# A change to a kernel

A Trainium2 kernel in raw Bass. Each change is traced through the code before it is run; then its result is given, and at the end why.

## The inputs

From the reference program:

~~~python
D_MODEL = 1024
BATCH = 1
SEQ = 512
DEPTH = 1
DEC_BATCH = 8
DEC_SEQ = 8
PAST_LEN = 1024
PAGE_SIZE = 128
GLA_HEADS = 4
GLA_DK = 64
GLA_DV = 128
GLA_GATE_RANK = 16
GLA_TAU = 16.0
GLA_CHUNK = 64
NSA_HEADS = 8
NSA_KV_HEADS = 2
NSA_GROUP = NSA_HEADS // NSA_KV_HEADS
NSA_HD = 64
CMP_LEN = 32
CMP_STRIDE = 16
SEL_BLOCK = 64
N_SEL = 8
WINDOW = 512
NSA_QBLOCK = 128
N_EXPERTS = 32
TOP_K = 4
D_EXPERT = 1024
SWIGLU_LIMIT = 7.0
SWIGLU_ALPHA = 1.702
MOE_BLOCK = 128
RMS_EPS = 1e-6
NEG_INF = -1e30
FORCE_SCORE = 1e4
GLA_QK_WIDTH = GLA_HEADS * GLA_DK
GLA_WIDTH = GLA_HEADS * GLA_DV
NSA_WIDTH = NSA_HEADS * NSA_HD
NSA_KV_WIDTH = 2 * NSA_KV_HEADS * NSA_HD
IN_SPLITS = (GLA_QK_WIDTH, GLA_QK_WIDTH, GLA_WIDTH, GLA_WIDTH, GLA_GATE_RANK,
             NSA_WIDTH, NSA_KV_WIDTH, NSA_KV_WIDTH, NSA_KV_WIDTH, 3 * NSA_HEADS)
D_IN = sum(IN_SPLITS)
MIX_WIDTH = GLA_WIDTH + NSA_WIDTH
kernel_name = "hymba_gla_nsa_moe_adaln_step"
~~~

The reference program's inputs, by name, type and shape:

~~~text
x_prompt: float32 [1, 512, 1024]
x_sample: float32 [8, 8, 1024]
c_prompt: float32 [1, 1024]
c_sample: float32 [8, 1024]
cache_cmp: float32 [1, 80, 128, 2, 2, 64]
cache_sel: float32 [1, 80, 128, 2, 2, 64]
state_win: float32 [1, 8, 512, 2, 2, 64]
state_gla: float32 [1, 8, 4, 64, 128]
page_table: int32 [8, 8]
w_ada: float32 [1, 1024, 6144]
b_ada: float32 [1, 6144]
g_mix: float32 [1, 1024]
g_ffn: float32 [1, 1024]
w_in: float32 [1, 1024, 2856]
w_a2: float32 [1, 16, 256]
b_a: float32 [1, 256]
g_gla: float32 [1, 128]
phi_pe: float32 [1, 2, 32, 64]
phi_w: float32 [1, 2, 2048, 64]
w_out: float32 [1, 1024, 1024]
w_router: float32 [1, 1024, 32]
b_router: float32 [1, 32]
w_gate: float32 [1, 32, 1024, 1024]
b_gate: float32 [1, 32, 1024]
w_up: float32 [1, 32, 1024, 1024]
b_up: float32 [1, 32, 1024]
w_down: float32 [1, 32, 1024, 1024]
b_down: float32 [1, 32, 1024]
g_final: float32 [1024]
~~~

## The kernel

This version passes the check below. Parts that the changes do not touch are left out, as marked.

~~~python
from contextlib import ExitStack
import numpy as np
import concourse.bass as bass
from concourse import mybir
F32 = mybir.dt.float32
F32R = mybir.dt.float32r
BF16 = mybir.dt.bfloat16
I32 = mybir.dt.int32
U32 = mybir.dt.uint32
ALU = mybir.AluOpType
ACT = mybir.ActivationFunctionType
AX = mybir.AxisListType
P = 128
D = 1024
KT = D // P
SEQ = 512
NSEQ, TS = 8, 8
NTOK = SEQ + NSEQ * TS
TILES = [(t * P, P) for t in range(SEQ // P)] + [(SEQ, NSEQ * TS)]
NT = len(TILES)
ST = NT - 1
PAST, PAGE = 1024, 128
GH, DK, DV, GRANK, CHUNK = 4, 64, 128, 16, 64
KVH, GRP, HD = 2, 4, 64
NE, TOPK, DE = 32, 4, 1024
# ... lines 26 to 30 left out
ARENA = 53200
# ... lines 32 to 37 left out
DIN = C_NG + 3 * KVH * GRP
# ... lines 39 to 41 left out
NCMP_P = SEQ // GAPS - 1
NCMP_S = PAST // GAPS - 1
# ... lines 44 to 84 left out
        self.nc, self.ctx, self.io = nc, ctx, io
        self.arena_at = (nc.sbuf_base + 31) // 32 * 32
        self.arena = ctx.enter_context(nc.sbuf_tensor("arena", [P, ARENA], F32))
        self.psum = ctx.enter_context(nc.psum_tensor("banks", [P, 8, 512], F32))
        self.top = 0
        self.sems, self.carried = [], []
    def sem(self, name, carry=False):
        s = self.nc.alloc_semaphore(name=name)
        (self.carried if carry else self.sems).append(s)
        return s
# ... lines 95 to 101 left out
    def named(self, name, at, words):
        return self.nc.alloc_sbuf_tensor_at(name, [P, words], F32, offset=self.arena_at + 4 * at)
    def take(self, words):
        at = self.top
        self.top += (words + 7) // 8 * 8
        return self.arena[:, at:at + words]
    def const(self, name):
        at, n = CONST_COLS[name]
        return self.consts[:, at:at + n]
class Stack:
    def __init__(self, core, at, end, tensor=None):
        self.tensor, self.at, self.end = core.arena if tensor is None else tensor, at, end
    def take(self, words):
        at = self.at
        self.at += (words + 7) // 8 * 8
        assert self.at <= self.end, (self.at, self.end)
        return self.tensor[:, at:at + words]
def linker(engine, sem, count=None):
    count = [0] if count is None else count
    def link(ins):
        count[0] += 1
        ins.then_inc(sem, 1)
        engine.wait_ge(sem, count[0])
    return link
# ... lines 126 to 137 left out
    own = Stack(core, core.z0, core.z0 + 2 * KT * CW)
    core.e1, core.e2, core.cum, core.kend = (own.take(2 * NTOK).rearrange("p (j n) -> p j n", j=2) for _ in range(4))
    core.dec = own.take(32).rearrange("p (j c) -> p j c", j=2)
    core.z_gla = own.at
def project(core):
    nc, io, ps = core.nc, core.io, core.psum
# ... lines 144 to 147 left out
    own = Stack(core, core.z0, ARENA)
    CH = KT * CW
# ... lines 150 to 165 left out
    gT, stat, ba, ggla = own.take(KT), own.take(2 * NT), own.take(2), own.take(DV)
# ... lines 167 to 189 left out
    s_const, s_c, s_x, s_b, s_g = (core.sem(n) for n in ("const_in", "c_in", "x_in", "b_ada_in", "g_mix_in"))
# ... lines 191 to 207 left out
    s_l, s_lg, s_cum, s_df = (core.sem(n) for n in ("softplus", "log_gate", "cum_ready", "to_end"))
    s_sig, s_gr, s_gate = (core.sem(n) for n in ("r_sigmoid", "r_gated", "gate_ready"))
    s_dve, s_act = core.sem("dve_p1"), core.sem("act_p1")
    core.s_const = s_const
    core.mod_d = nc.dram_tensor("modulation", [9, 6 * D], F32).ap()
    core.s_modout = core.sem("mod_out", carry=True)
    core.phi = core.arena[:, 0:2 * GAPS * P].rearrange("p (c l n) -> p c l n", c=2, l=GAPS)
    core.s_phi = core.sem("phi_in", carry=True)
# ... lines 216 to 618 left out
def gla(core):
    nc, io, ps = core.nc, core.io, core.psum
    proj, feat, mix = core.proj, core.feat, core.mix
    ident = core.const("ident")
    own = Stack(core, core.z_gla, core.z1 - 2 * DV - NSEQ * 2 * DV)
    CH = SEQ // CHUNK
# ... lines 625 to 627 left out
    kt = own.take(NT * 256).rearrange("p (t n) -> p t n", t=NT)
# ... lines 629 to 632 left out
    top = Stack(core, own.end, core.z1)
# ... lines 634 to 645 left out
    s_atp, s_att, s_u, s_s, s_o = (core.sem(n) for n in ("att_ps", "att_ready", "upd_ps", "state_ready", "o_ps"))
    s_kb, s_ub, s_dec, s_sb = (core.sem(n) for n in ("kb_ready", "updb_ps", "stateb_decayed", "stateb_ready"))
    s_osb, s_sq, s_ssq = (core.sem(n) for n in ("o_copied", "o_squared", "o_sumsq"))
    s_dve, s_act = core.sem("dve_p2"), core.sem("act_p2")
    core.s_kvout = core.sem("kv_stored", carry=True)
    core.n_kvout = 0
# ... lines 652 to 654 left out
    PAIRS = [(0, 2 * P), (2 * P, 2 * P), (SEQ, NTOK - SEQ)]
    def qk_ps(p, k):
        bank, at, n = (2 * p + k, 0, PAIRS[p][1]) if p < 2 else (7, 128 * k, PAIRS[p][1])
# ... lines 658 to 662 left out
    def att_at(t, e):
        bank, i = (e + 2 * (t // 2), t % 2) if t < ST else (4 + e, 0)
        n = TILES[t][1]
        return ps[0:n, bank, 256 * i:256 * i + 2 * n].rearrange("p (j n) -> p j n", j=2)
    def kt_at(t):
        bank, i = (6 + t // 2, t % 2) if t < ST else (4, 0)
        return ps[0:TILES[t][1], bank, 256 * i:256 * i + 256]
    def update_at(c):
        bank = (6 if c < CH // 2 else 0) + c % 2
        i = c % (CH // 2) // 2
        return ps[:, bank, 256 * i:256 * i + 256].rearrange("p (j v) -> p j v", j=2)
    def update_b_at(b):
        bank = (6 if b < NSEQ // 2 else 0) + b % (NSEQ // 2) // 2
        return ps[:, bank, 256 * (b % 2):256 * (b % 2) + 256].rearrange("p (j v) -> p j v", j=2)
    def out_at(t, e):
        bank, i = (2 + 2 * (t // 2) + e, t % 2) if t < ST else (4 + e, 0)
        return ps[0:TILES[t][1], bank, 256 * i:256 * i + 256].rearrange("p (j v) -> p j v", j=2)
    half = [slice(0, 64), slice(64, 128)]
    with nc.Block() as block:
# ... lines 682 to 868 left out
        def _(dve):
# ... lines 870 to 949 left out
            for i in range(2):
                bank = (6, 0)[i]
# ... lines 952 to 961 left out
    own = Stack(core, 0, core.z_consts)
    own.take(2 * GAPS * P)
    early = own.take(SLOTS // 2 * 512).rearrange("p (u n) -> p u n", u=SLOTS // 2)
    core.pages = [early[:, i, :] for i in range(SLOTS // 2)]
    core.pe_in = own.take(P)
    core.page_no = own.take(64).bitcast(I32)
    core.r4 = own.take(2 * GH * NT).rearrange("p (a t h) -> p a t h", a=2, t=NT)
    core.keep(core.s_phi)
    core.s_pageno = core.sem("page_numbers_in", carry=True)
    core.s_page = [[core.sem(f"page_in{i}_{u}", carry=True) for u in range(2)] for i in range(SLOTS)]
# ... lines 972 to 980 left out
    own = Stack(core, GQF * NTOK + 2 * SEQ // P * 256, GAF * NTOK, flat)
    core.identb, core.identx, core.causalx = (own.take(P // 2).bitcast(BF16) for _ in range(3))
    core.kzc = own.take(KVH * NCMP_P)
    own = Stack(core, GAF * NTOK + 2 * P, NF * NTOK, flat)
    core.maskb = own.take((P + 256 + 8 + 8 * NCMP_P) // 2).bitcast(BF16)
    core.qs = core.mix[:, ST, 512:1024].rearrange("p (b n) -> p b n", b=NSEQ)
def compress(core):
    nc, io, ps = core.nc, core.io, core.psum
    proj, ident = core.proj, core.const("ident")
    own = Stack(core, core.z0, core.z1)
    NB = NCMP_S
    core.kc = own.take((NSEQ + 1) * NB).rearrange("p (s n) -> p s n", n=NB)
    core.vc = own.take((NSEQ + 1) * P).rearrange("p (s n) -> p s n", n=P)
    kc, vc = core.kc, core.vc
    core.z_att = own.at
    phi, pe_in = core.phi, core.pe_in
    late = own.take(SLOTS // 2 * 512).rearrange("p (u n) -> p u n", u=SLOTS // 2)
    core.pages = pages = core.pages + [late[:, i, :] for i in range(SLOTS // 2)]
    HALF = NSEQ // 2
# ... lines 1000 to 1012 left out
    s_acc, s_part, s_whole, s_kc, s_vt = (core.sem(n) for n in ("sums_ps", "other_half_moved", "halves_added", "kc_ready", "vT_ready"))
    def evacuated(eng, n):
        eng.wait_ge(s_tra if n % 2 == 0 else s_trd, n // 2 + 1)
    def evacuate(eng, n, copy):
# ... lines 1017 to 1029 left out
        seqs, nb = (1, NCMP_P) if i == NSEQ else (HALF, NCMP_S)
# ... lines 1031 to 1035 left out
    s_norm, s_sq, s_ssq, s_ln, s_rs = (core.sem(n) for n in ("gla_normed", "gla_squared", "gla_sumsq", "gla_log", "gla_rstd"))
    r4, mix = core.r4, core.mix
    sq = own.take(2 * 512).rearrange("p (t d) -> p t d", t=2)
    with nc.Block() as block:
# ... lines 1040 to 1058 left out
        def _(pe):
            def turn(n):
# ... lines 1061 to 1076 left out
                else:
                    pe.wait_ge(s_vt, {0: 1, NSEQ: 2, HALF: 3}[i])
                    seqs, nb = (1, NCMP_P) if i == NSEQ else (HALF, NCMP_S)
# ... lines 1080 to 1104 left out
        def _(act):
# ... lines 1106 to 1116 left out
            def finish(half):
                for c, dst in enumerate((kc, vT)):
# ... lines 1119 to 1125 left out
                    if half == 0:
                        act.activation(dst[:, NSEQ, 0:NCMP_P], whole[:, 0, c, SUB_P:SUB_P + NCMP_P], ACT.Identity,
                                       bias=pe_bias).then_inc(s_vt if c else s_kc, 1)
# ... lines 1129 to 1209 left out
def past_buffers(core):
    core.z_past = core.z1 - 4 * PAST // PAGE * 256 - 64
    top = Stack(core, core.z_past, core.z1)
    core.table = top.take(64).bitcast(I32)
    core.sel = top.take(4 * PAST // PAGE * 256).rearrange("p (u k n) -> p u k n", u=4, k=PAST // PAGE)
    core.win = core.proj[:, 0:ST, 0:SEQ // P * 256].rearrange("p u (k n) -> p u k n", k=SEQ // P)
    core.s_table = core.sem("table2_in", carry=True)
    more = core.feat.rearrange("p i n -> p (i n)")[:, GQF * NTOK:GQF * NTOK + 2 * SEQ // P * 256]
    core.more_win = more.rearrange("p (u k n) -> p u k n", u=2, k=SEQ // P)
    core.s_sel = [core.sem(f"sel_in{i}", carry=True) for i in range(HELD)]
    core.s_win = [core.sem(f"old_win_in{i}", carry=True) for i in range(HELD)]
# ... lines 1221 to 1238 left out
def prompt_attention(core):
    nc, io, ps = core.nc, core.io, core.psum
    proj, feat, mix, ident, kc, vc = core.proj, core.feat, core.mix, core.const("ident"), core.kc, core.vc
    past_buffers(core)
    own = Stack(core, core.z_att, core.z_past)
    core.gates = own.take(NT * 24).rearrange("p (t n) -> p t n", t=NT)
    core.z_samp = own.at
# ... lines 1246 to 1257 left out
    SC = HD ** -0.5
# ... lines 1259 to 1267 left out
    s_dve = core.sem("dve_p4")
# ... lines 1269 to 1283 left out
    with nc.Block() as block:
# ... lines 1285 to 1300 left out
        def _(act):
# ... lines 1302 to 1305 left out
            def exp_cmp(u):
                act.wait_ge(s_mc, u + 1)
                for h in range(KVH):
                    last = act.activation(pc[:, u % 2, h, :], ps[:, BACK, CMP + h * NCMP_P:CMP + (h + 1) * NCMP_P], ACT.Exp,
                                          scale=SC, bias=mx[:, u % 2, h:h + 1], accum_out=su[:, u % 2, h:h + 1])
                last.then_inc(s_pc, 1)
            def exps(u, b):
                nk = keys_of(u)
                act.wait_ge(s_m[b], u + 1)
                for h in range(KVH):
                    i = 2 + 2 * b + h
                    last = act.activation(pp[:, u % 2, b, h, 0:nk], ps[:, 2 * b + h, 0:nk], ACT.Exp, scale=SC,
                                          bias=mx[:, u % 2, i:i + 1], accum_out=su[:, u % 2, i:i + 1])
# ... lines 1319 to 1393 left out
        def _(pe):
# ... lines 1395 to 1437 left out
            def values(u):
                if u >= 1:
                    pe.wait_ge(s_oc, u)
                nb = u // GRP + 1
# ... lines 1442 to 1487 left out
def sample_attention(core):
    nc, io, ps = core.nc, core.io, core.psum
    proj, feat, mix, ident, kc, vc = core.proj, core.feat, core.mix, core.const("ident"), core.kc, core.vc
    gates, identb, maskb = core.gates, core.identb, core.maskb
    own = Stack(core, core.z_samp, core.z1 - 4 * PAST // PAGE * 256 - 64)
    low = Stack(core, 0, core.z_consts)
    s_vin, s_win = core.s_sel, core.s_win
    NP, R = PAST // PAGE, NSEQ * TS
    NWT = SEQ // P
    NKS, NKW = PAST + R, SEQ + R
    NU, SC = NSEQ // 2, HD ** -0.5
# ... lines 1499 to 1512 left out
    core.nsa_d = nsa_d = nc.dram_tensor("nsa_rows", [KVH, GRP, NSEQ, TS, HD], F32).ap()
# ... lines 1514 to 1516 left out
    core.wout0, core.wout1, core.y0 = output_buffers(core)
    wout0, wout1, y0 = core.wout0, core.wout1, core.y0
    core.s_right = [core.sem(f"w_out_right_in{a}", carry=True) for a in range(2)]
# ... lines 1520 to 1532 left out
    s_ms, s_mw, s_es, s_ew = (core.sem(n) for n in ("sel_max", "win_max", "sel_exp", "win_exp"))
    s_pv, s_res = (core.sem(n) for n in ("pv_ps", "res_ready"))
    core.s_rout = s_rout = [core.sem(f"res_out{u}", carry=True) for u in range(2)]
    s_wo, s_turned, s_kept, s_yp, s_y = (core.sem(n) for n in (
        "w_out_left_in", "mix_turned_ps", "mix_turned", "y_left_ps", "y_left"))
    s_dve = core.sem("dve_p5")
    def evacuate(eng, n, copy):
# ... lines 1540 to 1542 left out
        if kind == "p":
            rows = 64 if r == 2 else P
            nb = 3 if r == 2 else 4
# ... lines 1546 to 1552 left out
    with nc.Block() as block:
# ... lines 1554 to 1589 left out
        def _(act):
# ... lines 1591 to 1612 left out
            for i in range(NU):
                last = act.activation(pc[:, i, 0:NCMP_S], ps[:, O, CMP + i * NCMP_S:CMP + (i + 1) * NCMP_S], ACT.Exp, scale=SC,
                                      bias=mxc[:, i:i + 1], accum_out=suc[:, i:i + 1])
# ... lines 1616 to 1864 left out
    own = Stack(core, 0, words, core.named("routing", core.z_consts - words, words))
    core.xg = own.take(D)
    core.row_of, core.weight_of = own.take(NSLOT).bitcast(I32), own.take(NSLOT)
    core.tokens, core.none = own.take(1).bitcast(I32), own.take(1).bitcast(I32)
    core.blocks = own.take(NSLOT + 5).bitcast(I32)
    core.eye, core.unit = own.take(P), own.take(1)
    core.s_xg = core.sem("rows_gathered", carry=True)
# ... lines 1872 to 1889 left out
    pool.indirect_dma_start(core.xg, None, core.h2_d, bass.IndirectOffsetOnAxis(ap=core.tokens.bitcast(U32), axis=0),
                            bounds_check=NTOK - 1, oob_is_err=False).then_inc(core.s_xg, 16)
def output_and_router(core):
    nc, io, ps = core.nc, core.io, core.psum
    x, mix, ident = core.x, core.mix, core.const("ident")
    routing_tables(core)
    own = Stack(core, core.pf, core.z1)
    core.gate2 = own.take(2 * D).rearrange("p (w n) -> p w n", w=2)
    core.z_moe = own.at
    own.take(KT * NTOK + KT * D)
    hole = [core.pf + 2 * D + i * DIN + 512 for i in range(3)]
    wout0, wout1, y0 = core.wout0, core.wout1, core.y0
    mixST = mix[:, ST, 0:KT * (NTOK - SEQ)].rearrange("p (k n) -> p k n", k=KT)
    gate2 = core.gate2
    core.w, core.mats, core.s_w = expert_weights(core)
    late = Stack(core, core.z_late, ARENA - N_SPLIT)
    core.at_row = at_row = late.take(NT * TOPK * P).rearrange("p (t j r) -> p t j r", t=NT, j=TOPK)
# ... lines 1907 to 1915 left out
    wt = own.take(NT * TOPK).rearrange("p (t j) -> p t j", t=NT)
# ... lines 1917 to 1920 left out
    ex_out = [core.arena[:, hole[0] + 512:hole[0] + 512 + D], own.take(D)]
    ex_ffn = [core.arena[:, at:at + 2 * D].rearrange("p (v n) -> p v n", v=2) for at in hole[1:3]]
    h2T = own.take(KT * P).rearrange("p (k n) -> p k n", k=KT)
    stat = own.take(2 * NT)
# ... lines 1925 to 1931 left out
    cnt, nover, oend, ones = (own.take(NE) for _ in range(4))
# ... lines 1933 to 1936 left out
    ek = own.take(NSLOT + 5)
    dummy = own.take(1)
# ... lines 1939 to 1947 stand in the diff
    upper.take(NTOK)
    THREE = 3 * NE
    expw = upper.take(NT * 3 * NE).rearrange("p (t a e) -> p t a e", t=NT, a=3)
    bdown = upper.take(D)
# ... lines 1952 to 1965 stand in the diff
    s_took = core.sem("ranks_read")
    s_half, s_back = core.sem("w_out_rest_in"), core.sem("nsa_in")
# ... lines 1968 to 1972 left out
    core.s_begun = core.sem("begin_out", carry=True)
    with nc.Block() as block:
        @block.sync
        def _(sp):
            sp.dma_start(wr, io["w_router"].rearrange("a (p k) n -> (a p) k n", k=KT)).then_inc(s_rt, 16)
            sp.dma_start(br, io["b_router"].to_broadcast([P, NE])).then_inc(s_rt, 16)
# ... lines 1979 to 1986 left out
            sp.dma_start(ex_out[0], core.mod_d[0:1, 2 * D:3 * D].to_broadcast([P, D])).then_inc(s_exp[0], 16)
            load_x(0)
            sp.dma_start(gffn, io["g_ffn"].to_broadcast([P, D])).then_inc(s_w, 16)
            sp.dma_start(ex_ffn[0].rearrange("p v n -> p (v n)"), core.mod_d[0:1, 3 * D:5 * D].to_broadcast([P, 2 * D])
# ... lines 1991 to 1993 left out
            for s in range(NSEQ):
                rows = slice(TS * s, TS * s + TS)
                sp.dma_start(ex_out[1][rows, :], core.mod_d[1 + s:2 + s, 2 * D:3 * D].to_broadcast([TS, D])).then_inc(s_exps, 16)
                sp.dma_start(ex_ffn[1][rows].rearrange("p v n -> p (v n)"),
                             core.mod_d[1 + s:2 + s, 3 * D:5 * D].to_broadcast([TS, 2 * D])).then_inc(s_exps, 16)
            for t, (t0, n) in enumerate(TILES):
                sp.wait_ge(s_h, t + 1)
                sp.dma_start(core.h2_d[t0:t0 + n, :], h2[0:n, t % 2, :]).then_inc(s_h2o[t % 2], 16)
# ... lines 2002 to 2009 stand in the diff
                        sp.dma_start(gate2[TS * s:TS * s + TS, 1, :], core.mod_d[1 + s:2 + s, 5 * D:6 * D].to_broadcast([TS, D])
# ... lines 2011 to 2017 stand in the diff
                sp.wait_ge(s_h2o[u], 16 * ((NT + 1 - u) // 2))
# ... lines 2019 to 2037 stand in the diff
            pool.wait_ge(s_first, 3)
# ... lines 2039 to 2045 stand in the diff
                v = src.rearrange("s (p k) -> s k p", k=KT)
                for kt in range(KT):
                    last = pe.transpose(ps[:, bank + kt // 4, (kt % 4) * n:(kt % 4) * n + n], v[:, kt, :], ident[0:n, 0:n])
                return last
            def turn_samples():
# ... lines 2051 to 2054 left out
                last.then_inc(s_mt, 1)
            def project_out(t):
                n = TILES[t][1]
                if t == ST:
                    pe.wait_ge(s_mta, 1)
                    pe.wait_ge(s_mtd, 1)
                    pe.wait_ge(s_res, 1)
# ... lines 2062 to 2156 left out
        def _(act):
# ... lines 2158 to 2174 left out
            for t, (t0, n) in enumerate(TILES):
# ... lines 2176 to 2182 left out
                link(act.activation(stat[0:n, NT + t:NT + t + 1], stat[0:n, t:t + 1], ACT.Ln,
                                    scale=1.0 / D, bias=core.const("eps")[0:n, :]))
                act.activation(stat[0:n, NT + t:NT + t + 1], stat[0:n, NT + t:NT + t + 1], ACT.Exp,
                               scale=-0.5).then_inc(s_rs, 1)
# ... lines 2187 to 2196 left out
            def begin_read(t):
                t0, n = TILES[t]
                bank = 4 - 4 * (t % 2)
# ... lines 2200 to 2349 left out
LIMIT, ALPHA = 7.0, 1.702
def is_zero(n):
    return isinstance(n, int) and n == 0
# ... lines 2353 to 2363 left out
def load_quarter(core, sp, e, m, q, place):
    sp.dma_start(core.w[:, place, :, :],
                 core.mats[m][bass.ds(e, 1), :, q * QK:(q + 1) * QK, :].rearrange("e p k n -> (e p) k n")
                 ).then_inc(core.s_w[place], 16)
RING_Q = 4
def experts(core):
# ... lines 2370 to 2377 left out
    def own(name, words):
        start = at[0]
        at[0] += (words + 7) // 8 * 8
        assert at[0] <= core.z_late
# ... lines 2382 to 2389 stand in the diff
    last_row, last_weight = own("last_block_rows", 1).bitcast(I32), own("last_block_weights", 1)
# ... lines 2391 to 2403 stand in the diff
    dve_count = [0]
    x, gate2, iota, eps = core.x, core.gate2, core.const("iota_p"), core.const("eps")
    f = Stack(core, core.z_late, ARENA - N_SPLIT).take(NT * D).rearrange("p (t d) -> p t d", t=NT)
    gfin, hot, junk, last_y = xg, g[:, 0:NTOK], u, s
    stat, row, rowf, rowt = own("final_stat", 2 * NT), own("root_loaded", 1), own("last_rows", 1), own("last_rows_by_tile", NT)
    FINAL = [ST] + list(range(ST))
    BANK = {ST: GB, 0: UB, 1: TB, 2: DB, 3: GB}
    s_f = [core.sem(f"sums_in{t}") for t in range(NT)]
    s_gf, s_hot, s_last, s_read = (core.sem(n) for n in (
        "g_final_in", "last_rows_marked", "last_rows_ps", "last_rows_read"))
    s_x, s_rms, s_o, s_out, s_act = (core.sem(n) for n in (
# ... lines 2415 to 2422 stand in the diff
        quarter = j + (0 if prev is None else 8)
        number = j if prev is None else first_of(prev) + j
# ... lines 2425 to 2428 left out
    with nc.Block() as block:
        @block.sync
# ... lines 2431 to 2464 stand in the diff
                step(k, k - 1)
            e = expert(nb1)
            quarters(2, e, nb1, 0)
            sp.wait_ge(s_yo, 16 * nb1)
            for t in FINAL:
                t0, n = TILES[t]
                sp.dma_start(f[0:n, t, :], core.ffn_d[t0:t0 + n, :]).then_inc(s_f[t], 16)
            sp.wait_ge(s_xtp, nb)
            sp.dma_start(gfin, io["g_final"].unsqueeze(0).to_broadcast([P, D])).then_inc(s_gf, 16)
            for i, t in enumerate(FINAL):
# ... lines 2475 to 2480 left out
        def _(pool):
            nb, nb1, nb2, nb3 = used_blocks(pool)
            def take_waits(sem, n):
                if not is_zero(n):
                    pool.wait_ge(sem, n)
                pool.tensor_tensor(sums[s_sum.index(sem)], one, one, ALU.add).then_inc(sem, 1)
            def gather(k):
                pool.wait_ge(s_xg, 16 * k)
                pool.tensor_tensor(tokens, core.row_of[:, bass.ds(k, 1)], none, ALU.add).then_inc(s_tok, 1)
                pool.wait_ge(s_tok, k)
                pool.wait_ge(s_xtp, k)
                take_waits(s_sum[0], k - 1)
                gather_rows(core, pool)
            def take_row(n, done):
                if not is_zero(done):
                    pool.wait_ge(s_yo, 16 * done)
                pool.tensor_tensor(row_out, core.row_of[:, bass.ds(done, 1)], none, ALU.add).then_inc(s_rowo, 1)
                pool.tensor_tensor(weight_out, core.weight_of[:, bass.ds(done, 1)], none.bitcast(F32), ALU.add).then_inc(s_rowo, 1)
            def add_rows(n, done):
                pool.wait_ge(s_rowo, 2 * n)
                pool.wait_ge(s_y, n)
                take_waits(s_sum[1], done)
                pool.indirect_dma_start(core.ffn_d, bass.IndirectOffsetOnAxis(ap=row_out.bitcast(U32), axis=0), y, None,
                                        bounds_check=NTOK - 1, oob_is_err=False, compute_op=ALU.add).then_inc(s_yo, 16)
# ... lines 2505 to 2508 left out
            pool.wait_ge(s_tab, 1)
            with pool.Fori(4, nb) as k:
# ... lines 2511 to 2513 left out
            pool.tensor_tensor(last_row, core.row_of[:, bass.ds(nb1, 1)], none, ALU.add).then_inc(s_lastrow, 1)
            pool.tensor_tensor(last_weight, core.weight_of[:, bass.ds(nb1, 1)], none.bitcast(F32), ALU.add).then_inc(s_lastrow, 1)
            for n, done in ((nb2, nb3), (nb1, nb2)):
                take_row(n, done)
# ... lines 2518 to 2528 stand in the diff
                    pe.wait_ge(s_rest, before + q + 1)
                    for i in range(QK):
                        kt = QK * q + i
                        hi = [high[:, j % RING_Q, i, c * 512:(c + 1) * 512] for c in range(2)]
                        lo = [rest[:, j % RING_Q, i, c * 512:(c + 1) * 512] for c in range(2)]
                        terms = [(xs[0], hi[0], 0), (xs[0], hi[1], 1), (xs[0], lo[0], 0), (xs[0], lo[1], 1),
# ... lines 2535 to 2541 stand in the diff
                v = src.rearrange("s (p k) -> s k p", k=KT)
                for kt in range(KT):
                    last = pe.transpose(ps[:, TB + kt // 4, (kt % 4) * P:(kt % 4 + 1) * P], v[:, kt, :], ident)
                last.then_inc(sem, 1)
            def gate(k, before):
                pe.wait_ge(s_xt, k + 1)
# ... lines 2548 to 2555 stand in the diff
            def turn_rows(k, first=False):
                pe.wait_ge(s_xg, 16 * (k + 1))
                if not first:
                    pe.wait_ge(s_at, k - 1)
                elif k == 1:
                    pe.wait_ge(s_xt, 1)
                turn(xg, s_xtp)
            def turn_act(k):
                pe.wait_ge(s_a, k)
                pe.wait_ge(s_xt, k + 1)
                turn(u, s_atp)
            def down(n, done, before, last=False):
                pe.wait_ge(s_at, n)
                if is_zero(done):
                    pe.wait_ge(s_tab, 1)
                else:
                    pe.wait_ge(s_y, done)
                product(2, (ah, al), DB, before, range(2))
                if last:
                    pe.wait_ge(s_a, nb)
                    turn(u, s_atp)
                product(2, (ah, al), DB, before, range(2, 4))
            def overflow():
                pe.wait_ge(s_over, 1)
                for t, (t0, n) in enumerate(TILES):
                    for j in range(TOPK):
                        last = pe.matmul(ps[:, DB, 0:2 * OVER], core.at_row[0:n, t, j, :],
# ... lines 2583 to 2589 stand in the diff
            up(0, 4)
            turn_rows(1, first=True)
            overflow()
            def step(k, prev, last=False):
                gate(k, first_of(prev))
                turn_act(k)
                up(k, first_of(prev) + 4)
                if not last:
                    turn_rows(k + 1)
                down(k, prev, first_of(prev) + 8, last)
# ... lines 2600 to 2603 left out
            pe.wait_ge(s_at, nb)
            product(2, (xh, xl), GB, first_of(nb1))
# ... lines 2606 to 2617 left out
            pe.wait_ge(s_y, nb)
# ... lines 2619 to 2625 left out
        def _(act):
            def high_part(j, prev):
                v, quarter, number = landed(j, prev)
                act.wait_ge(s_w[quarter % LANDING], 16 * (quarter // LANDING + 1) + (0 if prev is None else 32 * prev))
                if not (prev is None and j < RING_Q):
                    act.wait_ge(s_used, number - (RING_Q - 1))
# ... lines 2632 to 2634 left out
            def rows_T(k):
                act.wait_ge(s_xtp, k + 1)
                rounded(xh, s_xh)
            def acts_T(k):
                act.wait_ge(s_atp, k)
                rounded(ah, s_ah)
# ... lines 2641 to 2648 stand in the diff
                act.activation(last_y, ps[:, GB:GB + 2, :].rearrange("p b n -> p (b n)"), ACT.Copy, scale=last_weight
                               ).then_inc(s_y, 1)
            def weigh(n, done, used):
                act.wait_ge(s_used, used)
                act.wait_ge(s_rowo, 2 * n)
                if not is_zero(done):
                    act.wait_ge(s_yo, 16 * done)
                act.activation(y, ps[:, DB:DB + 2, :].rearrange("p b n -> p (b n)"), ACT.Copy, scale=weight_out
                               ).then_inc(s_y, 1)
# ... lines 2658 to 2661 left out
            nb, nb1, nb2, _ = used_blocks(act)
# ... lines 2663 to 2670 left out
            def step(k, prev, last=False):
# ... lines 2672 to 2680 left out
                if last:
                    act.wait_ge(s_atp, nb)
# ... lines 2683 to 2685 left out
                weigh(k, prev, first_of(prev) + 12)
# ... lines 2687 to 2692 left out
            link = linker(act, s_act)
            link(act.activation(row, one, ACT.Sqrt))
            for i, t in enumerate(FINAL):
                n = TILES[t][1]
                act.wait_ge(s_x, i + 1)
                link(act.activation(junk[0:n, :], x[0:n, t, :], ACT.Square, accum_out=stat[0:n, t:t + 1]))
                act.activation(stat[0:n, NT + t:NT + t + 1], stat[0:n, t:t + 1], ACT.Sqrt, scale=1.0 / D, bias=eps[0:n, :]
# ... lines 2700 to 2706 stand in the diff
                dve.tensor_tensor(rest[:, j % RING_Q].bitcast(F32R), v, high[:, j % RING_Q], ALU.subtract).then_inc(s_rest, 1)
            def rest_T(hi, lo, sem, n, out):
                dve.wait_ge(sem, n)
                dve.tensor_tensor(lo.bitcast(F32R), ps[:, TB:TB + 2, :].rearrange("p b n -> p (b n)"), hi, ALU.subtract).then_inc(out, 1)
            def read_gate(k, used):
# ... lines 2712 to 2732 stand in the diff
                rest_part(j, None)
            nb, nb1, nb2, _ = used_blocks(dve)
            rest_part(6, None)
            read_gate(0, 4)
            place_overflow(core, dve, linker(dve, s_dve, dve_count)).then_inc(s_over, 1)
            rest_part(7, None)
            rest_part(0, 0)
# ... lines 2740 to 2745 stand in the diff
            def step(k, prev, last=False):
                at = first_of(prev)
                for j in range(4, 7):
                    rest_part(j, prev)
                read_gate(k, at + 4)
                if is_zero(prev):
                    dve.wait_ge(s_ob, 1)
# ... lines 2753 to 2760 stand in the diff
                if not last:
                    rest_T(xh, xl, s_xh, k + 2, s_xt)
                rest_part(0, k)
                if last:
                    rest_T(xh, xl, s_ah, nb, s_at)
                for j in range(1, 4):
                    rest_part(j, k)
# ... lines 2768 to 2771 left out
            link = linker(dve, s_dve, dve_count)
# ... lines 2773 to 2775 left out
            def sum_up(i, t):
                n = TILES[t][1]
                ft, gate = f[0:n, t, :], gate2[0:n, int(t == ST), :]
# ... lines 2779 to 2794 left out
            for t, (t0, n) in enumerate(TILES):
                link(dve.tensor_scalar(rowt[:, t:t + 1], rowf, float(-t0), None, ALU.add))
                dve.tensor_scalar(hot[:, t0:t0 + n], iota[:, 0:n], rowt[:, t:t + 1], None, ALU.is_equal
                                  ).then_inc(s_hot, 1)
            for i, t in enumerate(FINAL):
# ... lines 2800 to 2806 left out
INPUTS = ["x_prompt", "x_sample", "c_prompt", "c_sample", "cache_cmp", "cache_sel", "state_win", "state_gla",
          "page_table", "w_ada", "b_ada", "g_mix", "g_ffn", "w_in", "w_a2", "b_a", "g_gla", "phi_pe", "phi_w", "w_out",
          "w_router", "b_router", "w_gate", "b_gate", "w_up", "b_up", "w_down", "b_down", "g_final"]
# ... lines 2810 to 2812 left out
ZONE = ARENA - 22464 - NT * D - NF * NTOK
def build(nc, io, stages=None):
    with ExitStack() as ctx:
        core = Core(nc, ctx, io)
        core.x = core.take(NT * D).rearrange("p (t d) -> p t d", t=NT)
        core.mod = core.take(3 * 512).rearrange("p (b n) -> p b n", b=3)
        core.z_consts = core.top
        core.consts = core.take(N_CONST_A + N_CONST_B)
        core.pf = core.top
        core.proj_flat = core.take(NT * DIN)
        core.proj = core.proj_flat.rearrange("p (t n) -> p t n", t=NT)
        core.z0, core.z1 = core.top, core.top + ZONE
# ... lines 2825 to 2846 left out
~~~

## The check

Each version is built for the chip and then run in the instruction-level simulator with its race detector on. The run must end, and the outputs must be finite and agree with the reference within bounds. A version can fail by a data race, a semaphore race, a deadlock, NaN or inf, wrong values, a read of memory that it has not written, or a refusal by the build. The simulator fills memory that was never written with NaN and refuses most reads of bytes that still belong to an earlier tile. The race detector takes semaphore waits and drains, with what follows from them, as order. Queue order serves between TensorE's matmuls and transposes, except in the row-tile case below; on another engine it does not order a compute instruction's write after an earlier compute instruction's read, whatever the distance. It also counts as data races, when nothing orders them, two engines on one PSUM bank and 32-partition quadrant, reads included; two matmuls from different row tiles of one tiling mode into one bank and quadrant; and two Pool instructions in which different Q7 cores both read or both write the same 16 partitions, the cores being counted from each operand's start partition. A wait on an engine's compute instruction covers its earlier compute instructions. Most reads of SBUF or PSUM bytes last written under another tensor's name are refused, padding included.

## Change 1, to the kernel above

~~~diff
--- before.py
+++ after.py
@@ -1939,9 +1939,6 @@
     placed = Stack(core, core.z1, core.z1 + NT * D)
     at_exp = placed.take(NT * TOPK * 2 * NE).rearrange("p (t j w e) -> p t j w e", t=NT, j=TOPK, w=2)
     upper = Stack(core, core.z1 + NT * D + ST * 512, ARENA)
-    BQ = D * NE // P
-    b32 = core.arena[:, hole[0]:hole[0] + 2 * BQ]
-    bparts = upper.take(3 * 2 * BQ // 2).bitcast(BF16).rearrange("p (a n) -> p a n", a=3)
     bsplit = core.named("down_bias_split", upper.at, D)[:, 0:D]
     upper.take(D)
     expwT = core.named("expert_weights_turned", upper.at, NTOK)[:, 0:NTOK]
@@ -1952,14 +1949,13 @@
     begin = [gffn, junk, h2[:, 1, :], gffn, h2[:, 0, :]]
     core.h2_d = nc.dram_tensor("h2_rows", [NTOK, D], F32).ap()
     core.ffn_d = nc.dram_tensor("ffn_rows", [NTOK, D], F32).ap()
-    core.bias_d = nc.dram_tensor("bias_parts", [NE, D // BQ, 3, 2, BQ], BF16).ap()
-    (s_w, s_wo, s_b, s_rt, s_exps, s_exd, s_mt, s_mta, s_mtd, s_yp, s_res, s_rs, s_h, s_hd, s_hd1, s_htp, s_ht, s_lp,
-     s_lg, s_nv, s_ew, s_ohr, s_rk, s_place, s_tb, s_tab, s_bp, s_bo, s_wb, s_bd) = (core.sem(n) for n in (
-         "g_ffn_in", "w_out_in", "biases_in", "router_in", "sample_mod_in", "scales_ready", "mixT_ps",
+    (s_w, s_wo, s_rt, s_exps, s_exd, s_mt, s_mta, s_mtd, s_yp, s_res, s_rs, s_h, s_hd, s_hd1, s_htp, s_ht, s_lp,
+     s_lg, s_nv, s_ew, s_ohr, s_rk, s_place, s_tb, s_tab, s_wb, s_bd) = (core.sem(n) for n in (
+         "g_ffn_in", "w_out_in", "router_in", "sample_mod_in", "scales_ready", "mixT_ps",
          "mixT_by_act", "mixT_by_dve", "y_ps", "residual", "rstd2_ready", "h2_ready", "h2_out0", "h2_out1", "h2T_ps",
          "h2T_ready", "logits_ps", "logits_ready", "neg_max", "weights_exp", "chosen", "ranks_ps", "placed",
-         "table_ps", "table_ready", "bias_parts", "bias_out", "bf16_consts", "down_bias_in"))
-    s_dve, s_act, s_pool = core.sem("dve_p6"), core.sem("act_p6"), core.sem("pool_p6")
+         "table_ps", "table_ready", "bf16_consts", "down_bias_in"))
+    s_dve, s_act = core.sem("dve_p6"), core.sem("act_p6")
     s_x, s_first = [core.sem(f"x_again_in{t}") for t in range(NT)], core.sem("first_rows_ready")
     s_exp, s_gate2 = [core.sem(f"prompt_mod_in{i}") for i in range(2)], core.sem("ffn_gates_in")
     s_h2o = [s_hd, s_hd1]
@@ -2002,8 +1998,6 @@
                 if t == 0:
                     for i in range(3):
                         sp.dma_start(bdown[NE * i:NE * i + NE, :], io["b_down"][0]).then_inc(s_bd, 16)
-                    for i, name in enumerate(("b_gate", "b_up")):
-                        sp.dma_start(b32[:, i * BQ:(i + 1) * BQ], io[name][0].rearrange("e (q n) -> (e q) n", n=BQ)).then_inc(s_b, 16)
                 if t == 1:
                     sp.dma_start(gate2[:, 0, :], core.mod_d[0:1, 5 * D:6 * D].to_broadcast([P, D])).then_inc(s_gate2, 16)
                     for s in range(NSEQ):
@@ -2011,7 +2005,6 @@
                                      ).then_inc(s_gate2, 16)
                 if t == ST:
                     sp.wait_ge(s_yp, NT)
-                    sp.wait_ge(s_bp, 1)
                     for i in range(LANDING):
                         load_quarter(core, sp, 0, i // 4, i % 4, i)
             for u in range(2):
@@ -2019,19 +2012,8 @@
             sp.wait_ge(s_gate2, 16 * (1 + NSEQ))
         @block.gpsimd
         def _(pool):
-            link = linker(pool, s_pool)
             pool.memset(core.none, 0).then_inc(s_first, 1)
             pool.memset(core.xg, 0.0).then_inc(s_first, 1)
-            pool.wait_ge(s_b, 32)
-            for a in range(3):
-                if a < 2:
-                    link(pool.tensor_copy(bparts[:, a, :], b32))
-                    link(pool.tensor_tensor(b32, b32, bparts[:, a, :], ALU.subtract))
-                else:
-                    pool.tensor_copy(bparts[:, a, :], b32).then_inc(s_bp, 1)
-            pool.wait_ge(s_bp, 1)
-            pool.dma_start(core.bias_d.rearrange("e q a m n -> (e q) (a m n)"), bparts.rearrange("p a n -> p (a n)")
-                           ).then_inc(s_bo, 16)
             pool.wait_ge(s_first, 2)
             pool.wait_ge(s_tab, 1)
             pool.tensor_tensor(core.tokens, core.row_of[:, 0:1], core.none, ALU.add).then_inc(s_first, 1)
@@ -2039,7 +2021,6 @@
             for u in range(2):
                 pool.wait_ge(s_h2o[u], 16 * ((NT + 1 - u) // 2))
             gather_rows(core, pool)
-            pool.wait_ge(s_bo, 16)
         @block.tensor
         def _(pe):
             def to_feature_major(src, n, bank):
@@ -2382,8 +2363,7 @@
         return core.named(name, start, words)[:, 0:words]
     ident, one = core.eye, core.unit
     w, s_w = core.w, core.s_w
-    bias = own("block_biases", 512 // 2).bitcast(BF16)
-    ones = own("bias_ones", P // 2).bitcast(BF16)
+    seven = own("limit", 2)
     xg, tokens, none = core.xg, core.tokens, core.none
     sums = [own(f"wait_taken{i}", 1) for i in range(2)]
     row_out, weight_out = own("block_rows", 1).bitcast(I32), own("block_weights", 1)
@@ -2391,13 +2371,14 @@
     g, u, s, y = (own(name, D) for name in ("gates", "ups", "sigmoids", "weighed"))
     GB, UB, DB, TB = 0, 2, 4, 6
     s_bias = [core.sem(f"bias_in{i}") for i in range(2)]
+    s_seven, s_part, s_room, s_clip = core.sem("limit_ready"), core.sem("gate_times_sigmoid"), core.sem("gate_room"), core.sem("up_clipped")
     s_high, s_rest, s_used = (core.sem(n) for n in ("quarters_rounded", "quarters_split", "quarters_used"))
     s_xg = core.s_xg
-    s_ones, s_rowo, s_xtp, s_xh, s_xt = (core.sem(n) for n in (
-        "ones_ready", "weights_taken", "xT_ps", "xT_rounded", "xT_split"))
+    s_rowo, s_xtp, s_xh, s_xt = (core.sem(n) for n in (
+        "weights_taken", "xT_ps", "xT_rounded", "xT_split"))
     s_g, s_u, s_sig, s_a, s_atp, s_ah, s_at = (core.sem(n) for n in (
         "gate_read", "up_read", "sigmoid", "act_ready", "aT_ps", "aT_rounded", "aT_split"))
-    s_y, s_yo, s_t = core.sem("down_read"), core.sem("rows_added"), core.sem("swiglu_part")
+    s_y, s_yo = core.sem("down_read"), core.sem("rows_added")
     s_tok = core.sem("tokens_taken")
     s_ob, s_tab, s_dve = core.sem("overflow_ps"), core.sem("overflow_table"), core.sem("dve_p7")
     s_over = core.sem("overflow_placed")
@@ -2415,8 +2396,6 @@
         "x_final", "root_mean_square", "out_ready", "out_stored", "act_p7"))
     s_lastrow = core.sem("last_block_taken")
     s_sum = [core.sem("gather_allowed"), core.sem("add_allowed")]
-    def bias_row(m, c):
-        return 64 * m + 32 * c
     def first_of(prev):
         return 8 + 12 * prev
     def landed(j, prev):
@@ -2431,34 +2410,30 @@
         def _(sp):
             def expert(k):
                 return sp.value_load(blocks[0:1, bass.ds(k, 1)], min_val=0, max_val=NE - 1)
-            def biases(m, e, used):
-                if used is not None:
-                    sp.wait_ge(s_used, used)
-                for c in range(2):
-                    r0 = bias_row(m, c)
-                    sp.dma_start(bias[r0:r0 + 3, :].rearrange("a (q n) -> a q n", q=2),
-                                 core.bias_d[bass.ds(e, 1), 2 * c:2 * c + 2, :, m, :].rearrange("e q a n -> (e a) q n")
-                                 ).then_inc(s_bias[m], 16)
-            def quarters(m, e, prev, c):
-                for q in range(4):
+            def load_biases(m, e):
+                sp.dma_start((g, u)[m], core.io[("b_gate", "b_up")[m]][0][bass.ds(e, 1), :].to_broadcast([P, D])
+                             ).then_inc(s_bias[m], 16)
+            def quarters(m, e, prev, c, some=range(4)):
+                for q in some:
                     sp.wait_ge(s_rest, 12 * prev + c + q + 9 - LANDING)
                     load_quarter(core, sp, e, m, q, (8 + c + q) % LANDING)
             e = expert(0)
-            biases(0, e, None)
-            biases(1, e, None)
             for q in range(2, 4):
                 sp.wait_ge(s_rest, q - 1)
                 load_quarter(core, sp, e, 1, q, q - 2)
+            sp.wait_ge(core.s_begun, 16 * ST)
+            for m in range(2):
+                load_biases(m, e)
             def step(k, prev):
-                free = 1 if is_zero(prev) else 12 * prev
                 e = expert(k)
-                biases(0, e, free)
-                biases(1, e, free)
                 quarters(0, e, prev, 0)
-                e = expert(k)
-                quarters(1, e, prev, 4)
-                e = expert(prev)
-                quarters(2, e, prev, 8)
+                quarters(1, e, prev, 4, range(1))
+                sp.wait_ge(s_a, k)
+                load_biases(0, e)
+                quarters(1, e, prev, 4, range(1, 4))
+                quarters(2, expert(prev), prev, 8)
+                sp.wait_ge(s_atp, k)
+                load_biases(1, e)
             nb, nb1 = used_blocks(sp, 2)
             step(1, 0)
             with sp.Fori(2, nb) as k:
@@ -2518,11 +2493,6 @@
                 add_rows(n, done)
         @block.tensor
         def _(pe):
-            def start_with_bias(m, n, bank):
-                pe.wait_ge(s_bias[m], 32 * n)
-                for c in range(2):
-                    r0 = bias_row(m, c)
-                    pe.matmul(ps[:, bank + c, :], ones[r0:r0 + 3, :], bias[r0:r0 + 3, :], start=True, stop=False)
             def product(m, xs, bank, before, some=range(4)):
                 for q in some:
                     j = 4 * m + q
@@ -2535,7 +2505,7 @@
                                  (xs[1], hi[0], 0), (xs[1], hi[1], 1)]
                         for x, wt, c in terms:
                             last = pe.matmul(ps[:, bank + c, :], x[:, kt * P:(kt + 1) * P].bitcast(F32R), wt.bitcast(F32R),
-                                             start=(m == 2 and kt == 0 and x is xs[0] and wt is hi[c]),
+                                             start=(kt == 0 and x is xs[0] and wt is hi[c]),
                                              stop=(kt == KT - 1 and x is xs[1]))
                     last.then_inc(s_used, 1)
             def turn(src, sem):
@@ -2548,8 +2518,6 @@
                 if not is_zero(k):
                     pe.wait_ge(s_g, k)
                     pe.wait_ge(s_u, k)
-                start_with_bias(0, k + 1, GB)
-                start_with_bias(1, k + 1, UB)
                 product(0, (xh, xl), GB, before)
             def up(k, before):
                 product(1, (xh, xl), UB, before)
@@ -2583,7 +2551,6 @@
                                          core.at_over[0:n, t, j].rearrange("p w k -> p (w k)"),
                                          start=(t == 0 and j == 0), stop=(t == NT - 1 and j == TOPK - 1))
                 last.then_inc(s_ob, 1)
-            pe.wait_ge(s_ones, 1)
             turn_rows(0, first=True)
             nb, nb1, nb2, _ = used_blocks(pe)
             gate(0, 0)
@@ -2641,8 +2608,11 @@
             def sigmoid(k):
                 act.wait_ge(s_g, k + 1)
                 if is_zero(k):
+                    act.wait_ge(s_seven, 1)
                     act.wait_ge(core.s_begun, 16 * ST)
-                act.activation(s, g, ACT.Sigmoid, scale=ALPHA).then_inc(s_sig, 1)
+                act.activation(s, g, ACT.Relu, scale=-1.0, bias=seven[:, 0:1]).then_inc(s_room, 1)
+                act.wait_ge(s_room, k + 1)
+                act.activation(s, s, ACT.Sigmoid, scale=-ALPHA, bias=seven[:, 1:2]).then_inc(s_sig, 1)
             def weigh_last():
                 act.wait_ge(s_used, first_of(nb1) + 4)
                 act.wait_ge(s_lastrow, 2)
@@ -2700,7 +2670,8 @@
                                ).then_inc(s_rms, 1)
         @block.vector
         def _(dve):
-            dve.memset(ones, 1.0).then_inc(s_ones, 1)
+            dve.memset(seven[:, 0:1], LIMIT)
+            dve.memset(seven[:, 1:2], LIMIT * ALPHA).then_inc(s_seven, 1)
             def rest_part(j, prev):
                 v, _, number = landed(j, prev)
                 dve.wait_ge(s_high, number + 1)
@@ -2712,21 +2683,21 @@
                 dve.wait_ge(s_used, used)
                 if is_zero(k):
                     dve.wait_ge(core.s_begun, 16 * ST)
-                else:
-                    dve.wait_ge(s_a, k)
-                dve.tensor_scalar(g, ps[:, GB:GB + 2, :].rearrange("p b n -> p (b n)"), LIMIT, None, ALU.min).then_inc(s_g, 1)
+                dve.wait_ge(s_bias[0], 16 * (k + 1))
+                dve.tensor_tensor(g, ps[:, GB:GB + 2, :].rearrange("p b n -> p (b n)"), g, ALU.add).then_inc(s_g, 1)
+            def gated(k):
+                dve.wait_ge(s_sig, k + 1)
+                dve.scalar_tensor_tensor(g, g, LIMIT, s, ALU.min, ALU.mult).then_inc(s_part, 1)
             def read_up(k, used):
                 dve.wait_ge(s_used, used)
-                if not is_zero(k):
-                    dve.wait_ge(s_atp, k)
-                dve.tensor_scalar(u, ps[:, UB:UB + 2, :].rearrange("p b n -> p (b n)"), -LIMIT, LIMIT, ALU.max, ALU.min
-                                  ).then_inc(s_u, 1)
+                dve.wait_ge(s_bias[1], 16 * (k + 1))
+                dve.tensor_tensor(u, ps[:, UB:UB + 2, :].rearrange("p b n -> p (b n)"), u, ALU.add).then_inc(s_u, 1)
             def activate(k):
                 dve.wait_ge(s_u, k + 1)
-                dve.scalar_tensor_tensor(u, u, 1.0, g, ALU.add, ALU.mult).then_inc(s_t, 1)
-                dve.wait_ge(s_t, k + 1)
-                dve.wait_ge(s_sig, k + 1)
-                dve.tensor_tensor(u, u, s, ALU.mult).then_inc(s_a, 1)
+                dve.tensor_scalar(u, u, -LIMIT, LIMIT, ALU.max, ALU.min).then_inc(s_clip, 1)
+                dve.wait_ge(s_clip, k + 1)
+                dve.wait_ge(s_part, k + 1)
+                dve.scalar_tensor_tensor(u, u, 1.0, g, ALU.add, ALU.mult).then_inc(s_a, 1)
             rest_part(0, None)
             rest_T(xh, xl, s_xh, 1, s_xt)
             for j in range(1, 6):
@@ -2740,6 +2711,7 @@
             read_up(0, 8)
             rest_T(xh, xl, s_xh, 2, s_xt)
             rest_part(1, 0)
+            gated(0)
             activate(0)
             for j in range(2, 4):
                 rest_part(j, 0)
@@ -2753,8 +2725,10 @@
                     write_table(core, dve, linker(dve, s_dve, dve_count), NE, NSLOT, DB).then_inc(s_tab, 1)
                 rest_part(7, prev)
                 rest_T(ah, al, s_ah, k, s_at)
-                for j in range(8, 11):
+                for j in range(8, 10):
                     rest_part(j, prev)
+                gated(k)
+                rest_part(10, prev)
                 read_up(k, at + 8)
                 activate(k)
                 rest_part(11, prev)
~~~

### Trace

**Step 1. Inventory, in diff order.**
- Routing stage buffers: `BQ`, `b32` (in `hole[0]`) and `bparts` (3·512/2 = 768 words of `upper`) go; `bsplit`, `expwT`, `expw`, `bdown` sit 768 words lower.
- Routing DRAM tensor `bias_d` and semaphores `s_b`, `s_bp`, `s_bo`, `s_pool` go.
- SP in routing: two `b32` loads and `sp.wait_ge(s_bp, 1)` go. Pool: the split chain, its DMA and the closing wait go.
- Experts: `bias` (256 words) and `ones` (64) go; `seven` (8 padded) comes; later `own` names move down 312 words.
- New semaphores `s_seven`, `s_part`, `s_room`, `s_clip`; `s_ones`, `s_t` go.
- SP: `load_biases` broadcasts a bias row into `g` or `u`, after `s_begun`, `s_a`, `s_atp`.
- PE: `start_with_bias` goes; `start=` now applies for every `m`.
- ACT: `sigmoid` becomes Relu then Sigmoid through `s`.
- DVE: `seven` memsets, `read_gate`/`read_up` add in place, new `gated`, reordered `activate`, `rest_part(10)` after `gated`.

**Step 2. Semaphore tuple.** The left side has 17 names to `s_lp` and 10 more to `s_bd`: 27. The strings count 15 to "h2T_ps", 8 more to "placed", then 4: 27. Pairing is kept: "table_ready" to `s_tab`, "bf16_consts" to `s_wb`, "down_bias_in" to `s_bd`. It unpacks.

**Step 3. Is anything left waiting on a removed increment?** `s_bp` had waiters in SP and Pool, both removed; `s_bo` had the final Pool wait, removed; `s_ones` had `pe.wait_ge(s_ones, 1)`, removed. `s_first` still counts two memsets and the token add, so 2 and 3 are reached. The `s_bp` wait guarded `b32` against `load_quarter`; with `b32` gone, `s_h` and `s_yp` still precede those loads. The lower placement of `bsplit` and `bdown` depends on who last used that zone. `bdown` is loaded behind `s_h` ≥ 1, as `b32` was, and `bparts` wrote in the same zone after that. Lines that use the rest of the zone are left out.

**Step 4. Do the shifted expert buffers meet live bytes?** Relative to the old `bias` start, `seven` is at 0, `sums` at 8, the small rows at 24 to 56, `g` at 56, `u` at 1080, `s` at 2104. Old `bias` and `ones` covered 0 to 320 and were written at block start without `s_begun`, so the small ones fall in bytes that were free at once. `g` and `u` are first written by SP after `sp.wait_ge(core.s_begun, 16 * ST)`, the same guard the old DVE write of `g` used. Old `g` began at 368, and old `s` at 2416 could be written by ACT beside `place_overflow`. New `u` touches 1392 to 2104 before `place_overflow`, where old `u` came after it. The body of `place_overflow` is left out; nothing printed puts its scratch there.

**Step 5. PSUM start flags.** For `m` = 0, q = 0, i = 0, kt = 0: `(xs[0], hi[0], 0)` starts bank GB and `(xs[0], hi[1], 1)` starts GB+1. `wt is hi[c]` holds because `terms` contains those same objects. The `lo` and `xs[1]` terms have start false. The PSUM page of the Trainium skill says a first matmul clears the bits of its own 2 KiB bank, so each bank is started once, before anything accumulates. `gate(k)` still waits `s_g` and `s_u` ≥ k before overwriting GB and, later, UB.

**Step 6. Arithmetic.** Relu gives r = max(7 − g, 0) = 7 − min(g, 7). Sigmoid takes −ALPHA·r + 7·ALPHA = ALPHA·min(g, 7). `gated` gives min(g, 7)·s. `activate` clips u to ±7, then (u + 1)·g. This is the old result with the bias added in fp32.

**Step 7. Are new operands legal and written?** `seven[:, 0:1]` is a [P, 1] fp32 bias in SBUF, written by DVE; ACT waits `s_seven` ≥ 1, and the second memset's increment covers the first. `read_gate` takes one PSUM input and one SBUF input, so the limit of one PSUM tensor holds. The bias source is a [1, 1024] row under `to_broadcast([P, D])`, the shape used for `mod_d`; a DMA source may repeat.

**Step 8. Ordering on `g`.** Block 0: DMA, `s_bias[0]` 16, DVE add, `s_g` 1, ACT Relu, `s_room` 1, Sigmoid, `s_sig` 1, `gated`, `s_part` 1, last op of `activate`, `s_a` 1. SP waits `s_a` ≥ 1, then loads row 1. The skill's VectorE page warns that the DRAIN does not secure a same-engine read after write; here `s_sig`, `s_clip` and `s_part` stand between the DVE pairs. At block k, `16 * (k + 1)` can only come from k + 1 loads, as each next load follows `s_a`. The final `hot` writes over `g` follow `s_ah` nb, hence `s_atp` and `s_a`.

**Step 9. Ordering on `u` and `s`.** `load_biases(1)` waits `s_atp` ≥ k, raised by `turn_act(k)`, PE's read of `u`. `s` is rewritten by Relu after `s_g` k + 1, and that DVE instruction comes later than `gated(k-1)`, so the wait covers the read. In-place Sigmoid waits `s_room`.

**Step 10. Can SP's new waits deadlock?** Place `q - 2` for quarters 6 and 7 fits LANDING = 6. Step (1, 0): quarters 8 to 11 need `s_rest` 3 to 6, quarter 12 needs 7, then SP waits `s_a` 1. DVE reaches `activate(0)` after splitting 0 to 9, all loaded by then. `read_gate(0)` needs the first bias, issued after `s_begun`, an earlier stage's event. After `s_a` 1, quarters 13 to 15 need 8 to 10 and 16 to 19 need 11 to 14; DVE splits 10 to 13 before `read_gate(1)`. `s_atp` 1 comes from PE after `gate(1)`. The bias for `u` precedes `read_up(1)`.

Step (2, 1): 20 to 23 need 15 to 18, and 24 needs 19, which is quarter 18, `rest_part(10, 0)`. Would that sit behind `s_a` 2? No: it precedes `activate(1)` on DVE. A middle k repeats this with 12 added. The last step is nb1, giving nb loads for nb reads.

**Step 11. `gated` between parts 9 and 10.** It needs ACT's `sigmoid(k)`. ACT's order in `step` is left out. High parts up to j = 11 need at most `s_used` at + 8, that is up quarters already split; the next block's first two need splits 8 and 9, already made. A sigmoid after the next block's third high part would close a cycle, and no printed line shows that.

**Step 12. Register `e`.** It is now held across `expert(prev)`. Each `value_load` returns its own value and there are two per step instead of three. No printed line rewrites it.

**Step 13. Weighing.** No fault was followed to a failure. The riskiest access is the SP write into `g` while a previous block may still be reading; `sp.wait_ge(s_a, k)` closes it, with `sp.wait_ge(s_atp, k)` for `u`. The remaining doubt lies in unseen placement (the earlier write of `u`, the lowered `upper` names) and in ACT's unseen order. The forecast is a pass.

Verdict before the run: it passes the check (chance of passing: 79 in 100).

### Result

The version passed the check.

## Why change 1 passed

A near version failed with a data race:

~~~text
RaceCondition: Single-core race (core 0)
WRITE(gate_biases_8017) without proper synchronization with prior op READ(routing_7195) which is PE instruction #2604, but this WRITE is only synchronized with PE instructions through #2603. The current op is SDMA packets on HWDGE queue of SP (qSPDynamicHW) engines 0,1,2,3,4,5,6,7,8,9,10,11,12,13,14,15 (#231 on engine 0).
[cut]
~~~

From that version to this one (the hunks that bear on the fault; 7 others are left out):

~~~diff
--- before.py
+++ after.py
@@ -2397,5 +2397,4 @@
     s_lastrow = core.sem("last_block_taken")
     s_sum = [core.sem("gather_allowed"), core.sem("add_allowed")]
-    biases = [core.named("gate_biases", core.z_mod, D)[:, 0:D], core.arena[:, core.z_consts + 2 * P:core.z_consts + 2 * P + D]]
     def first_of(prev):
         return 8 + 12 * prev
@@ -2413,5 +2412,5 @@
                 return sp.value_load(blocks[0:1, bass.ds(k, 1)], min_val=0, max_val=NE - 1)
             def load_biases(m, e):
-                sp.dma_start(biases[m], core.io[("b_gate", "b_up")[m]][0][bass.ds(e, 1), :].to_broadcast([P, D])
+                sp.dma_start((g, u)[m], core.io[("b_gate", "b_up")[m]][0][bass.ds(e, 1), :].to_broadcast([P, D])
                              ).then_inc(s_bias[m], 16)
             def quarters(m, e, prev, c, some=range(4)):
@@ -2420,21 +2419,20 @@
                     load_quarter(core, sp, e, m, q, (8 + c + q) % LANDING)
             e = expert(0)
-            sp.wait_ge(s_kept, 1)
             for q in range(2, 4):
                 sp.wait_ge(s_rest, q - 1)
                 load_quarter(core, sp, e, 1, q, q - 2)
-                load_biases(q - 2, e)
+            sp.wait_ge(core.s_begun, 16 * ST)
+            for m in range(2):
+                load_biases(m, e)
             def step(k, prev):
                 e = expert(k)
-                quarters(0, e, prev, 0, range(2))
-                sp.wait_ge(s_g, k)
+                quarters(0, e, prev, 0)
+                quarters(1, e, prev, 4, range(1))
+                sp.wait_ge(s_a, k)
                 load_biases(0, e)
-                quarters(0, e, prev, 0, range(2, 4))
-                quarters(1, e, prev, 4, range(3))
-                sp.wait_ge(s_u, k)
+                quarters(1, e, prev, 4, range(1, 4))
+                quarters(2, expert(prev), prev, 8)
+                sp.wait_ge(s_atp, k)
                 load_biases(1, e)
-                quarters(1, e, prev, 4, range(3, 4))
-                e = expert(prev)
-                quarters(2, e, prev, 8)
             nb, nb1 = used_blocks(sp, 2)
             step(1, 0)
@@ -2798,5 +2790,4 @@
         core = Core(nc, ctx, io)
         core.x = core.take(NT * D).rearrange("p (t d) -> p t d", t=NT)
-        core.z_mod = core.top
         core.mod = core.take(3 * 512).rearrange("p (b n) -> p b n", b=3)
         core.z_consts = core.top
~~~

The riskiest new access is the bias DMA that SP issues: a row lands straight in `g` or `u`, so SP must know that the bytes' last users are done.

On the first trip `sp.wait_ge(core.s_begun, 16 * ST)` stands before `load_biases`; the old DVE write of `g` had the same guard. Later, `sp.wait_ge(s_a, k)` follows the last read of `g` in `activate`, and `sp.wait_ge(s_atp, k)` follows PE's `turn(u, s_atp)`.

The near version put the gate bias at `core.z_mod`. `routing` ends at `core.z_consts`, 1536 words higher, and holds at least `xg` (1024) and `eye` (128). It therefore begins no higher than word 384 of that span, and the 1024-word `gate_biases` overlaps it. PE reads `xg` and `eye` in `turn`. The first load there waited only for `s_kept`, whose increment is not printed, and `s_rest`; no printed line places either after such a read. The message says so: the write is synchronized through PE #2603, the read is #2604, likely the first transpose of `xg`.

The rule comes from the check and the message: a write after another engine's read needs a wait chain. The passing version writes biases only into `g` and `u`, outside `routing`. Neither version has been run on a chip.

The trace in hindsight. The forecast was right. Steps 8 and 9 decided it, with step 4 for the first trip: they name `s_begun`, `s_a` and `s_atp` as what orders the bias DMAs after earlier users of `g` and `u`. Recounted: 27 semaphore names on each side, a shift of 312 words, `g` at 56, `u` at 1080, splits 0 to 9 before `activate(0)`. 

Steps resting on left-out lines include 3 (the zone's other users, and what `b32` was guarded against), 4 (the body of `place_overflow`) and 11 (ACT's order in `step`). For the simulator run, the pass settles the lowered `upper` names, the earlier write of `u` and the feared cycle around `gated`.

To carry over. When a DMA's destination moves into a buffer that other stages or engines use, find the last reader of those bytes under every name that covers them, and check that the issuing queue waits on something that follows that read, on the first trip as well as later ones.
